# A change to a kernel

A Trainium2 kernel in raw Bass. Each change is traced through the code before it is run; then its result is given, and at the end why.

## The inputs

From the reference program:

~~~python
D_MODEL = 1024
BATCH = 1
SEQ = 512
DEPTH = 2
N_A = DEPTH // 2
N_B = DEPTH - N_A
RET_HEADS = 4
RET_DK = D_MODEL // RET_HEADS
RET_DV = 2 * RET_DK
RET_CHUNK = 128
RET_ROT_BASE = 10000.0
NSA_HEADS = 16
NSA_GROUPS = 4
NSA_HD = D_MODEL // NSA_HEADS
NSA_REP = NSA_HEADS // NSA_GROUPS
L_CMP = 32
CMP_STRIDE = 16
L_SLC = 64
N_SELECT = 16
WINDOW = 512
CMP_HIDDEN = 4 * NSA_HD
Q_BLOCK = 128
ROPE_THETA = 500000.0
ROPE_DIMS = NSA_HD // 4
D_FF = -(-(8 * D_MODEL) // (3 * 256)) * 256
EPS = 1e-6
NEG = -1e30
BIG = 1e9
kernel_name = 'yoco_retnet_nsa_hybrid'
_drawn_inputs = setup_inputs
def setup_inputs(seed: int = 0) -> dict:
    key = jax.random.key(seed)
    ks = jax.random.split(key, 20)
    f32 = jnp.float32
    ret_in = 2 * RET_HEADS * RET_DK + 2 * RET_HEADS * RET_DV
    nsa_in = NSA_HEADS * NSA_HD + 3 * NSA_HEADS
    def w(k, shape, fan_in):
        return jax.random.normal(k, shape, f32) * (fan_in ** -0.5)
    def gain(k, shape):
        return 1.0 + 0.05 * jax.random.normal(k, shape, f32)
    return {
        'x': jax.random.normal(ks[0], (BATCH, SEQ, D_MODEL), f32),
        'norms': gain(ks[1], (DEPTH, 4, D_MODEL)),
        'ret_w_in': w(ks[2], (N_A, D_MODEL, ret_in), D_MODEL),
        'ret_gn': gain(ks[3], (N_A, RET_HEADS * RET_DV)),
        'ret_w_out': w(ks[4], (N_A, RET_HEADS * RET_DV, D_MODEL), RET_HEADS * RET_DV),
        'nsa_w_in': w(ks[5], (N_B, D_MODEL, nsa_in), D_MODEL),
        'nsa_w_out': w(ks[6], (N_B, NSA_HEADS * NSA_HD, D_MODEL), NSA_HEADS * NSA_HD),
        'kv_norm': gain(ks[7], (D_MODEL,)),
        'w_kv': w(ks[8], (D_MODEL, 6 * NSA_GROUPS * NSA_HD), D_MODEL),
        'cmp_pos_k': 0.1 * jax.random.normal(ks[9], (L_CMP, NSA_HD), f32),
        'cmp_pos_v': 0.1 * jax.random.normal(ks[10], (L_CMP, NSA_HD), f32),
        'cmp_w1_k': w(ks[11], (L_CMP * NSA_HD, CMP_HIDDEN), L_CMP * NSA_HD),
        'cmp_w2_k': w(ks[12], (CMP_HIDDEN, NSA_HD), CMP_HIDDEN),
        'cmp_w1_v': w(ks[13], (L_CMP * NSA_HD, CMP_HIDDEN), L_CMP * NSA_HD),
        'cmp_w2_v': w(ks[14], (CMP_HIDDEN, NSA_HD), CMP_HIDDEN),
        'ffn_w_in': w(ks[15], (DEPTH, D_MODEL, 2 * D_FF), D_MODEL),
        'ffn_w_out': w(ks[16], (DEPTH, D_FF, D_MODEL), D_FF),
    }
def setup_inputs(seed=0):
    import zlib
    import numpy as np
    out = dict(_drawn_inputs(seed))
    spreads = {}
    factors = {'cmp_pos_k': 4.803}
    for name, (base, spread) in spreads.items():
        noise = np.random.default_rng([zlib.crc32(name.encode()), seed]).standard_normal(out[name].shape)
        drawn = base * np.exp(spread * noise) if base else spread * noise
        out[name] = __import__('jax').numpy.asarray(drawn.astype(out[name].dtype))
    for name, factor in factors.items():
        out[name] = (out[name] * factor).astype(out[name].dtype)
    return out
~~~

## The kernel

This version passes the check below. Parts that the changes do not touch are left out, as marked.

~~~python
from contextlib import ExitStack
import numpy as np
import concourse.bass as bass
from concourse import mybir
F32 = mybir.dt.float32
F32R = mybir.dt.float32r
BF16 = mybir.dt.bfloat16
ALU = mybir.AluOpType
ACT = mybir.ActivationFunctionType
AX = mybir.AxisListType
P = 128
D = 1024
T = 512
TT = T // P
KD = D // P
W = 512
RH, DK, DV = 4, 256, 512
NH, NG, REP, HD = 16, 4, 4, 64
FF = 2816
FJ = FF // 256
KF = FF // P
NCMP = 31
CB = 32
LP = 16
ROT = 8
EPS = 1e-6
NEG = -1e30
RAW = 8
RING = 4
U_RET = 0
U_RO = U_RET + RH * 3 * KD
U_FI = [U_RO + 2 * 16, 0]
U_FO = [U_FI[0] + FJ * KD, 0]
U_KV = U_FO[0] + 2 * KF
U_Q0 = U_KV + 3 * KD
U_CMP = U_Q0 + KD
U_Q1 = U_CMP + LP
U_NO = U_Q1 + KD
U_FI[1] = U_NO + 2 * KD
U_FO[1] = U_FI[1] + FJ * KD
U_END = U_FO[1] + 2 * KF
SET_A, SET_B = 0, 4
# ... lines 43 to 72 left out
def lay_out_columns(norms, kv_norm, ret_gn, cmp_pos_k, cmp_pos_v):
    rows = [norms[0, 0], norms[0, 2], norms[1, 0], norms[1, 2], kv_norm, ret_gn[0]]
    cols = [r.reshape(-1, P).T for r in rows]
    cols += [p.reshape(LP, P).T for p in (cmp_pos_k, cmp_pos_v)]
    return np.ascontiguousarray(np.concatenate(cols, axis=1))
def yoco_kernel(nc, x, norms, ret_w_in, ret_w_out, nsa_w_in, nsa_w_out, w_kv,
                cmp_w1_k, cmp_w2_k, cmp_w1_v, cmp_w2_v, ffn_w_in, ffn_w_out, feature_columns,
                c_ret, c_decay, c_causal, c_small, out):
    with ExitStack() as ctx:
        def sb(name, shape, dt=F32, stack=ctx):
            return stack.enter_context(nc.sbuf_tensor(name, shape, dt))
        def sem(name):
            return ctx.enter_context(nc.semaphore(name))
# ... lines 86 to 89 left out
        work = sb("work", [P, 8, W])
# ... lines 91 to 100 left out
        base = sb("base", [P, 4, TT])
# ... lines 102 to 126 left out
            mv = sb("mv", [P, TT, 2], F32, s)
            gvar = sb("gvar", [P, 3, TT], F32, s)
        with ExitStack() as s:
            yT = sb("yT", [P, 2, 16, T], F32R, s)
        with ExitStack() as s:
            hT_f = sb("hT_f", [P, 2, KD, T], F32R, s)
            aT = sb("aT", [P, 2, KF, T], F32R, s)
        with ExitStack() as s:
            kvT = sb("kvT", [P, 2, KD, T], F32R, s)
# ... lines 136 to 156 left out
            blank = s.enter_context(nc.sbuf_tensor("over_cT", [P, 8 * T], F32))
# ... lines 158 to 167 left out
            oT = sb("oT", [P, 2, KD, T], F32R, s)
# ... lines 169 to 177 left out
        o_acc = normed_v
        ps = ctx.enter_context(nc.psum_tensor("ps", [P, 8, W], F32))
        names = """consts_in tables_in gain_in nsa_in w_hi w_lo w_used
            norm_sq norm_std norm_rstd normed hT_psum hT_hi hT_lo
            tile_out post_sq post_base post_std post_rstd post_gain x_ready masks casts
            rot_prod rot_sum qk_hi qk_lo v_hi v_lo s_full s_dec s_hi s_lo
            g_silu o_full o_bn o_mv o_var o_std o_rstd o_cent y_done yT_psum yT_hi yT_lo
            ff_silu ff_a ff_hi ff_lo
            kv_v kv_k rope_prod rope_done kd_hi kd_lo gw_hi gw_lo gate_full gate_done
            tp_full tp_act tp_dve shifted b_hi b_lo q_copied qs_hi qs_lo
            gate_sig gate_T_full hid_done hid_T_full hid_k_done rep_zero rep_done ckz_zero ckz_done cT_full cT_act cT_dve ck_full ck_hi ck_lo cv_full cv_done
            cs_full cs_masked cs_max cs_sub cs_exp cs_sum cs_inv cs_some cs_coef cs_tp cs_pT cs_pv o_cmp
            sc_full max_done exp_done pt_full pt_act pt_dve pv_done l_inv a_coef a_scaled a_pair o_added
            oT_psum oT_hi oT_lo stored""".split()
        S = {n: sem(n) for n in names}
# ... lines 193 to 195 left out
        T_LAG, V_LAG = 3, 5
        def by_act(n):
            return n % 3 == 0
        def copies(n, act_copies):
            return sum(by_act(m) == act_copies for m in range(n + 1))
        def plus(c, it, per):
            return c if it is None else c + it * per
        @block.sync
        def _(sp):
            def load(u, src, it=None, per=0, cols=1):
                if u >= RAW or it is not None:
                    sp.wait_ge(S["w_lo"], plus(u - RAW + 1, it, per))
                dst = raw[:, u % RAW, :]
                if cols > 1:
                    dst = dst.rearrange("p (c n) -> p c n", c=cols)
                sp.dma_start(dst, src).then_inc(raw_in[u % RAW], 16)
            ret = ret_w_in[0].rearrange("(k p) n -> p k n", p=P)
            ret_qk = ret[:, :, 0:2 * RH * DK].rearrange("p k (c n) -> p k c n", c=2)
            def head_loads(h, it):
                for k in range(KD):
                    load(k, ret_qk[:, k, :, bass.ds(h * DK, DK)], it, 24, cols=2)
                for part in range(2):
                    col = 2 * RH * DK + part * RH * DV
                    for k in range(KD):
                        load(KD * (part + 1) + k, ret[:, k, bass.ds(h * DV + col, DV)], it, 24)
# ... lines 221 to 225 left out
            def out_loads(u0, w, tiles):
                v = w.rearrange("(k p) n -> p k n", p=P)
                for half in range(2):
                    for k in range(tiles):
                        load(u0 + half * tiles + k, v[:, k, half * W:(half + 1) * W])
            out_loads(U_RO, ret_w_out[0], 16)
            def ffn_loads(layer):
                v = ffn_w_in[layer].rearrange("(k p) (c n) -> p k c n", p=P, c=2)
                u0 = U_FI[layer]
                with sp.Fori(0, FJ) as b:
                    for k in range(KD):
                        load(u0 + k, v[:, k, :, bass.ds(b * 256, 256)], b, KD, cols=2)
                out_loads(U_FO[layer], ffn_w_out[layer], KF)
# ... lines 239 to 260 left out
            def gain_load(i):
                layer, n = i // 2, 1 + 2 * (i % 2)
                pool.dma_start(gain_row[:], norms[layer, n:n + 1, :].broadcast_to([P, D])).then_inc(S["gain_in"], 16)
            gain_load(0)
            pool.wait_ge(S["consts_in"], 32)
            nc.gpsimd.tensor_copy(ident_b[:], ident).then_inc(S["y_done"], 1)
# ... lines 267 to 304 left out
                nc.gpsimd.tensor_tensor(o, o, otmp[:, 0, :], ALU.add).then_inc(S["o_added"], 1)
# ... lines 306 to 308 left out
        def _(act):
            A = nc.scalar.activation
            def hi(u, it=None, per=0):
                act.wait_ge(raw_in[u % RAW], plus(16 * (u // RAW + 1), it, 16 * (per // RAW)))
                if u >= RING:
                    act.wait_ge(S["w_used"], plus(u - 3, it, per))
                A(whi[:, u % RING, :], raw[:, u % RAW, :], ACT.Copy).then_inc(S["w_hi"], 1)
            def x_squares(j, t):
                A(normed_v[:, t, :], xs[:, t, :], ACT.Square, scale=D ** -0.5, accum_out=means[:, j, t:t + 1]
                  ).then_inc(S["norm_sq"], 1)
                act.wait_ge(S["norm_sq"], 4 * j + t + 1)
                A(std[:, j, t:t + 1], means[:, j, t:t + 1], ACT.Sqrt, bias=eps[:, 0:1]).then_inc(S["norm_std"], 1)
            def hT_hi(j, dests):
                if j == 0:
                    act.wait_ge(S["consts_in"], 32)
                for k in range(KD):
                    act.wait_ge(S["hT_psum"], 8 * j + k + 1)
                    for dst, gain in dests:
                        ins = A(dst[:, 0, k, :], ps[:, SET_B + k % 4, :], ACT.Copy,
                                scale=gains[:, gain, k:k + 1])
                    ins.then_inc(S["hT_hi"], 1)
            def half_square(i, half, t):
                A(normed_v[:, t, half * W:(half + 1) * W], ps[:, (SET_B, SET_A)[half] + t, :], ACT.Square,
                  scale=D ** -0.5, accum_out=halves[:, i, half, t:t + 1]).then_inc(S["post_sq"], 1)
            def out_phase(i, u0, tiles, before=None):
# ... lines 334 to 342 left out
                for t in range(TT + 1):
                    if t < TT:
                        if t < TT - 1:
                            act.wait_ge(S["tile_out"], 3 * i + t + 1)
                        else:
                            act.wait_ge(S["w_used"], u0 + 2 * tiles)
                        half_square(i, 1, t)
                        act.wait_ge(S["post_sq"], 8 * i + 5 + t)
# ... lines 351 to 370 left out
            with act.Fori(0, 2) as it:
                for p in range(2):
                    u0 = 24 * p
                    xb, yb = (SET_A, SET_B) if p == 0 else (SET_B, SET_A)
                    def n4(c):
                        return it * 8 + (4 * p + c)
                    for n in range(4, 12):
                        hi(u0 + n, it, 48)
                    for m in range(4):
                        act.wait_ge(S["rot_sum"], n4(m + 1))
                        A(qk_r[:, 0, m // 2, m % 2, :], work[:, 4 * (m // 2) + 2 * (m % 2), :], ACT.Copy
                          ).then_inc(S["qk_hi"], 1)
                    for n in range(12, 20):
                        hi(u0 + n, it, 48)
                    act.wait_ge(S["w_used"], it * 48 + (u0 + 16))
                    for t in range(TT):
                        A(v_r[:, 0, t, :], ps[:, yb + t, :], ACT.Copy).then_inc(S["v_hi"], 1)
                    at_col = 0
                    for j in range(TT):
                        w = T - j * P
                        act.wait_ge(S["s_dec"], n4(j + 1))
                        A(dec_r[:, 0, at_col:at_col + w], work[:, j, 0:w], ACT.Copy).then_inc(S["s_hi"], 1)
                        at_col += w
                    for n in range(20, 28):
                        hi(u0 + n, it, 48)
                    act.wait_ge(S["w_used"], it * 48 + (u0 + 24))
                    act.wait_ge(S["y_done"], n4(1))
                    for t in range(TT):
                        A(gate_r[:, t, :], ps[:, yb + t, :], ACT.Silu).then_inc(S["g_silu"], 1)
                    act.wait_ge(S["o_var"], it * 2 + (p + 1))
                    A(gvar[:, 1, :], gvar[:, 0, :], ACT.Sqrt).then_inc(S["o_std"], 1)
            def yT_hi(k):
                act.wait_ge(S["yT_psum"], k + 1)
                A(yT[:, 0, k, :], ps[:, SET_A + k % 4, :], ACT.Copy, scale=ret_gain[:, k:k + 1]
                  ).then_inc(S["yT_hi"], 1)
            for k in range(4):
                yT_hi(k)
            out_phase(0, U_RO, 16, yT_hi)
            def ffn(layer):
                hT_hi(1 + 2 * layer, [(hT_f, 1 + 2 * layer)])
                f0 = FJ * layer
                u0 = U_FI[layer]
                def job(b, par, first=False, it=None):
                    bank = SET_A if par % 2 == 0 else SET_B
                    q = par % 2
                    for n in range(4, 12):
                        hi(u0 + 8 * b + n, it, 16)
                    act.wait_ge(S["w_used"], plus(u0 + 8 * b + 8, it, 16))
                    if not first:
                        act.wait_ge(S["ff_a"], plus(2 * (f0 + b - 1), it, 4))
                    for f in range(2):
                        A(work[:, 2 * q + f, :], ps[:, bank + f, :], ACT.Silu).then_inc(S["ff_silu"], 1)
                    for f in range(2):
                        act.wait_ge(S["ff_a"], plus(2 * (f0 + b) + f + 1, it, 4))
                        if it is None:
                            dst = aT[:, 0, 2 * b + f, :]
                        else:
                            dst = aT[:, 0, bass.ds(it * 4 + (2 * b + f), 1), :]
                        A(dst, work[:, 4 + 2 * q + f, :] if it is None else work[:, 4 + 2 * q + f:5 + 2 * q + f, :],
                          ACT.Copy).then_inc(S["ff_hi"], 1)
                job(0, 0, True)
                job(1, 1, True)
                with act.Fori(0, 4) as it:
                    job(2, 0, it=it)
                    job(3, 1, it=it)
                job(10, 0)
                nc.scalar.preload_act_table(ACT.Sqrt)
                out_phase(1 + 2 * layer, U_FO[layer], KF)
            ffn(0)
            hT_hi(2, [(kvT, 4), (hT_n, 2)])
            def v_copies(c):
                bank = (SET_A, SET_B, SET_A)[c]
                act.wait_ge(S["w_used"], U_KV + KD * (c + 1))
                for t in range(TT):
                    dst = v_tok0[:, t, 256:512] if c == 0 else v_all[:, c - 1, t, :]
                    A(dst, ps[:, bank + t, 256:512], ACT.Copy).then_inc(S["kv_v"], 1)
            def tp_dst(m):
                if m < 8:
                    return cT[0:HD, m, :], HD
                if m < 24:
                    c, g, part = (m - 8) // 8, (m - 8) % 8 // 2, m % 2
                    return kT2[:, c, g, part, :], P
                return qT2[:, m - 24, :], P
            def tp_items(lo_m, hi_m):
                for m in range(lo_m, hi_m):
                    if m % 2 == 1:
                        dst, n = tp_dst(m)
                        act.wait_ge(S["tp_full"], m + 1)
                        A(dst, ps[0:n, (SET_A if m < 8 else SET_B) + m % 4, :], ACT.Copy).then_inc(S["tp_act"], 1)
            for n in range(4, 12):
                hi(U_KV + n)
            v_copies(0)
            for n in range(12, 16):
                hi(U_KV + n)
            for n in range(16, 20):
                hi(U_KV + n)
            v_copies(1)
            tp_items(0, 8)
            act.wait_ge(S["nsa_in"], 16 * 4)
            A(gwhi[:], gw[:], ACT.Copy).then_inc(S["gw_hi"], 1)
            for n in range(20, 28):
                hi(U_KV + n)
            v_copies(2)
            act.wait_ge(S["shifted"], 16)
            for n in range(8):
                hi(U_Q0 + 4 + n)
                for m in range(4 * n, 4 * n + 4):
                    kv_i, lp = divmod(m, LP)
                    A(bT[:, 0, kv_i, lp, :].rearrange("p (g n) -> p g n", g=NG),
                      cT[:, kv_i * 4:kv_i * 4 + 4, 2 * lp:2 * lp + 481:16], ACT.Identity,
                      bias=pos_sb[:, kv_i, lp:lp + 1]).then_inc(S["b_hi"], 1)
            def q_copies(j, bank):
                act.wait_ge(S["w_used"], (U_Q0, U_Q1)[j] + KD)
                for t in range(TT):
                    A(q_tok[:, j, t, :], ps[:, bank + t, :], ACT.Copy, scale=HD ** -0.5).then_inc(S["q_copied"], 1)
            def qs_hi(j):
                act.wait_ge(S["rope_done"], 2 * (4 + j))
                for t in range(TT):
                    A(qs[:, t, :, 0, :], q_tok[:, j, t, :].rearrange("p (h d) -> p h d", h=8), ACT.Copy
                      ).then_inc(S["qs_hi"], 1)
# ... lines 491 to 496 left out
            for n in range(16):
                hi(U_CMP + 4 + n)
                if n < 8:
                    c, t = divmod(n, TT)
                    act.wait_ge(S["rope_done"], 2 * (c + 2))
                    A(kd[:, c, t, :, 0, :].rearrange("p g (u d) -> p g u d", u=2),
                      k_tok[:, c, t, :].rearrange("p (g d) -> p g d", g=NG).unsqueeze(2)
                      .broadcast_to([P, NG, 2, HD]), ACT.Copy).then_inc(S["kd_hi"], 1)
                if n == 8:
                    qs_hi(0)
# ... lines 507 to 532 left out
            def p_copy(n):
                w = (n // 32 + 1) * P
                act.wait_ge(S["pt_full"], n + 1)
                if n >= 4:
                    act.wait_ge(S["pv_done"], n - 3)
                A(probT[:, n % 4, 0:w], ps[:, 4 + n % 2, 0:w], ACT.Copy).then_inc(S["pt_act"], 1)
# ... lines 539 to 550 left out
            def oT_hi(k):
                act.wait_ge(S["oT_psum"], k + 1)
                A(oT[:, 0, k, :], ps[:, SET_A + k % 4, :], ACT.Copy).then_inc(S["oT_hi"], 1)
# ... lines 554 to 559 left out
        def _(dve):
            V = nc.vector
            def lo(u, it=None, per=0):
                dve.wait_ge(S["w_hi"], plus(u + 1, it, per))
                V.tensor_tensor(wlo[:, u % RING, :], raw[:, u % RAW, :], whi[:, u % RING, :].bitcast(F32),
                                ALU.subtract).then_inc(S["w_lo"], 1)
            def normalise(j, t):
                dve.wait_ge(S["norm_std"], 4 * j + t + 1)
                V.reciprocal(rstd[:, j, t:t + 1], std[:, j, t:t + 1]).then_inc(S["norm_rstd"], 1)
                dve.wait_ge(S["norm_rstd"], 4 * j + t + 1)
                V.tensor_scalar(normed_v[:, t, :], xs[:, t, :], rstd[:, j, t:t + 1], None, ALU.mult
                                ).then_inc(S["normed"], 1)
            def hT_lo(j, dests):
                for k in range(KD):
                    dve.wait_ge(S["hT_hi"], 8 * j + k + 1)
                    for dst, gain in dests:
                        ins = V.scalar_tensor_tensor(
                            out=dst[:, 1, k, :], in0=ps[:, SET_B + k % 4, :], scalar=gains[:, gain, k:k + 1],
                            in1=dst[:, 0, k, :].bitcast(F32), op0=ALU.mult, op1=ALU.subtract)
                    ins.then_inc(S["hT_lo"], 1)
            def gained(i, half, t):
                V.tensor_tensor(normed_v[:, t, half * W:(half + 1) * W], ps[:, (SET_B, SET_A)[half] + t, :],
                                gain_row[:, half * W:(half + 1) * W], ALU.mult).then_inc(S["post_gain"], 1)
# ... lines 583 to 617 left out
            dve.wait_ge(S["tables_in"], 48)
            V.tensor_copy(causal_b[:], causal).then_inc(S["o_cent"], 1)
            with dve.Fori(0, 2) as it:
                for p in range(2):
                    u0 = 24 * p
                    xb, yb = (SET_A, SET_B) if p == 0 else (SET_B, SET_A)
                    def n4(c):
                        return it * 8 + (4 * p + c)
                    def n1(c=1):
                        return it * 2 + (p + c)
                    for n in range(4, 12):
                        lo(u0 + n, it, 48)
                    dve.wait_ge(S["w_used"], it * 48 + (u0 + 8))
                    dve.wait_ge(S["y_done"], n4(1))
                    for m in range(2):
                        a, b = ps[:, xb + 2 * m, :], ps[:, xb + 2 * m + 1, :]
                        for n, (src, f) in enumerate(((a, 0), (b, 1), (a, 1), (b, 0))):
                            V.tensor_tensor(work[:, 4 * m + n, :], src, rot_tab[:, f, :], ALU.mult
                                            ).then_inc(S["rot_prod"], 1)
                        dve.wait_ge(S["rot_prod"], it * 16 + (8 * p + 4 * m + 4))
                        V.tensor_tensor(work[:, 4 * m, :], work[:, 4 * m, :], work[:, 4 * m + 1, :], ALU.subtract
                                        ).then_inc(S["rot_sum"], 1)
                        V.tensor_tensor(work[:, 4 * m + 2, :], work[:, 4 * m + 2, :], work[:, 4 * m + 3, :],
                                        ALU.add).then_inc(S["rot_sum"], 1)
                    for m in range(4):
                        dve.wait_ge(S["qk_hi"], n4(m + 1))
                        V.tensor_tensor(qk_r[:, 1, m // 2, m % 2, :], work[:, 4 * (m // 2) + 2 * (m % 2), :],
                                        qk_r[:, 0, m // 2, m % 2, :].bitcast(F32), ALU.subtract
                                        ).then_inc(S["qk_lo"], 1)
                    for n in range(12, 20):
                        lo(u0 + n, it, 48)
                    for t in range(TT):
                        dve.wait_ge(S["v_hi"], n4(t + 1))
                        V.tensor_tensor(v_r[:, 1, t, :], ps[:, yb + t, :], v_r[:, 0, t, :].bitcast(F32),
                                        ALU.subtract).then_inc(S["v_lo"], 1)
                    dve.wait_ge(S["s_full"], n1())
# ... lines 654 to 659 left out
                    for j in range(TT):
                        w = T - j * P
                        dve.wait_ge(S["s_hi"], n4(j + 1))
                        V.tensor_tensor(dec_r[:, 1, at_col:at_col + w], work[:, j, 0:w],
                                        dec_r[:, 0, at_col:at_col + w].bitcast(F32), ALU.subtract
                                        ).then_inc(S["s_lo"], 1)
                        at_col += w
                    for n in range(20, 28):
                        lo(u0 + n, it, 48)
                    dve.wait_ge(S["o_full"], n1())
                    for t in range(TT):
                        V.bn_stats(bn[:, t, :], ps[:, xb + t, :]).then_inc(S["o_bn"], 1)
                    for t in range(TT):
                        dve.wait_ge(S["o_bn"], n4(t + 1))
                        dve.nop(nofuse=True)
                        V.bn_aggr(mv[:, t, :], bn[:, t, :]).then_inc(S["o_mv"], 1)
                    dve.wait_ge(S["o_mv"], n4(TT))
                    V.tensor_scalar(gvar[:, 0, :], mv[:, :, 1], EPS, None, ALU.add).then_inc(S["o_var"], 1)
                    dve.wait_ge(S["o_std"], n1())
                    V.reciprocal(gvar[:, 2, :], gvar[:, 1, :]).then_inc(S["o_rstd"], 1)
                    dve.wait_ge(S["o_rstd"], n1())
                    for t in range(TT):
                        V.tensor_scalar(work[:, 4 + t, :], ps[:, xb + t, :], mv[:, t, 0:1], gvar[:, 2, t:t + 1],
                                        ALU.subtract, ALU.mult).then_inc(S["o_cent"], 1)
            def yT_lo(k):
                dve.wait_ge(S["yT_hi"], k + 1)
                V.scalar_tensor_tensor(out=yT[:, 1, k, :], in0=ps[:, SET_A + k % 4, :],
                                       scalar=ret_gain[:, k:k + 1], in1=yT[:, 0, k, :].bitcast(F32),
                                       op0=ALU.mult, op1=ALU.subtract).then_inc(S["yT_lo"], 1)
            for k in range(4):
                yT_lo(k)
            out_phase(0, U_RO, 16, yT_lo)
            def ffn(layer):
                u0 = U_FI[layer]
                hT_lo(1 + 2 * layer, [(hT_f, 1 + 2 * layer)])
                f0 = FJ * layer
                def job(b, par, it=None):
                    bank = SET_A if par % 2 == 0 else SET_B
                    q = par % 2
                    for n in range(4, 12):
                        lo(u0 + 8 * b + n, it, 16)
                    for f in range(2):
                        dve.wait_ge(S["ff_silu"], plus(2 * (f0 + b) + f + 1, it, 4))
                        V.tensor_tensor(work[:, 4 + 2 * q + f, :], ps[:, bank + 2 + f, :], work[:, 2 * q + f, :],
                                        ALU.mult).then_inc(S["ff_a"], 1)
                    for f in range(2):
                        dve.wait_ge(S["ff_hi"], plus(2 * (f0 + b) + f + 1, it, 4))
                        if it is None:
                            a_hi, a_lo, src = aT[:, 0, 2 * b + f, :], aT[:, 1, 2 * b + f, :], work[:, 4 + 2 * q + f, :]
                        else:
                            k = bass.ds(it * 4 + (2 * b + f), 1)
                            a_hi, a_lo, src = aT[:, 0, k, :], aT[:, 1, k, :], work[:, 4 + 2 * q + f:5 + 2 * q + f, :]
                        V.tensor_tensor(a_lo, src, a_hi.bitcast(F32), ALU.subtract).then_inc(S["ff_lo"], 1)
                job(0, 0)
                job(1, 1)
                with dve.Fori(0, 4) as it:
                    job(2, 0, it)
                    job(3, 1, it)
                job(10, 0)
                out_phase(1 + 2 * layer, U_FO[layer], KF)
            ffn(0)
            hT_lo(2, [(kvT, 4), (hT_n, 2)])
            def rope(buf, heads, r):
                v = buf.rearrange("p t (h d) -> p t h d", d=HD)
                a, b = v[:, :, :, 0:ROT], v[:, :, :, ROT:2 * ROT]
                cos = rope_tab[:, 0].unsqueeze(2).broadcast_to([P, TT, heads, ROT])
                sin = rope_tab[:, 1].unsqueeze(2).broadcast_to([P, TT, heads, ROT])
                t = [rope_t[:, n, 0:TT * heads * ROT].rearrange("p (t h e) -> p t h e", t=TT, h=heads)
                     for n in range(4)]
                for n, (src, f) in enumerate(((a, cos), (b, sin), (a, sin), (b, cos))):
                    V.tensor_tensor(t[n], src, f, ALU.mult).then_inc(S["rope_prod"], 1)
                dve.wait_ge(S["rope_prod"], 4 * (r + 1))
                V.tensor_tensor(a, t[0], t[1], ALU.subtract).then_inc(S["rope_done"], 1)
                V.tensor_tensor(b, t[2], t[3], ALU.add).then_inc(S["rope_done"], 1)
            def kv_job(c):
                bank = (SET_A, SET_B, SET_A)[c]
                dst = v_tok0[:, :, 0:256] if c == 0 else k_tok[:, c - 1]
                for t in range(TT):
                    dve.wait_ge(S["kv_v"], 4 * c + t + 1)
                    V.tensor_copy(dst[:, t, :], ps[:, bank + t, 0:256]).then_inc(S["kv_k"], 1)
                dve.wait_ge(S["kv_k"], 4 * (c + 1))
                rope(dst, NG, c)
            def tp_items(lo_m, hi_m):
                for m in range(lo_m, hi_m):
                    if m % 2 == 0:
                        if m < 8:
                            dst, n = cT[0:HD, m, :], HD
                        elif m < 24:
                            dst, n = kT2[:, (m - 8) // 8, (m - 8) % 8 // 2, 0, :], P
                        else:
                            dst, n = qT2[:, m - 24, :], P
                        dve.wait_ge(S["tp_full"], m + 1)
                        V.tensor_copy(dst, ps[0:n, (SET_A if m < 8 else SET_B) + m % 4, :]).then_inc(S["tp_dve"], 1)
            for n in range(4, 12):
                lo(U_KV + n)
            kv_job(0)
            for n in range(12, 20):
                lo(U_KV + n)
            kv_job(1)
            tp_items(0, 8)
            dve.wait_ge(S["gw_hi"], 1)
            V.tensor_tensor(gwlo[:], gw[:], gwhi[:].bitcast(F32), ALU.subtract).then_inc(S["gw_lo"], 1)
            for n in range(20, 28):
                lo(U_KV + n)
            kv_job(2)
            for n in range(8):
# ... lines 766 to 775 left out
            def qs_lo(j):
                for t in range(TT):
                    dve.wait_ge(S["qs_hi"], 4 * j + t + 1)
                    V.tensor_tensor(qs[:, t, :, 1, :], q_tok[:, j, t, :].rearrange("p (h d) -> p h d", h=8),
                                    qs[:, t, :, 0, :].bitcast(F32), ALU.subtract).then_inc(S["qs_lo"], 1)
# ... lines 781 to 852 left out
            def p_copy(n):
                w = (n // 32 + 1) * P
                dve.wait_ge(S["pt_full"], n + 1)
                if n >= 4:
                    dve.wait_ge(S["pv_done"], n - 3)
                V.tensor_copy(probT[:, n % 4, 0:w], ps[:, 4 + n % 2, 0:w]).then_inc(S["pt_dve"], 1)
# ... lines 859 to 886 left out
            def oT_lo(k):
                dve.wait_ge(S["oT_hi"], k + 1)
                V.tensor_tensor(oT[:, 1, k, :], ps[:, SET_A + k % 4, :], oT[:, 0, k, :].bitcast(F32),
                                ALU.subtract).then_inc(S["oT_lo"], 1)
# ... lines 891 to 895 left out
        def _(pe):
            M = nc.tensor.matmul
            def unit(u, it=None, per=0):
                pe.wait_ge(S["w_lo"], plus(u + 1, it, per))
            def rows(bank, h, k, u, t, start, stop):
                r = u % RING
                a_hi, a_lo = h[:, 0, k, t * P:(t + 1) * P], h[:, 1, k, t * P:(t + 1) * P]
                M(ps[:, bank + t, :], a_hi, whi[:, r, :], start=start, stop=False)
                M(ps[:, bank + t, :], a_hi, wlo[:, r, :], start=False, stop=False)
                return M(ps[:, bank + t, :], a_lo, whi[:, r, :], start=False, stop=stop)
            def by_token(bank, h, k, u, start, stop):
                for t in range(TT):
                    last = rows(bank, h, k, u, t, start, stop)
                last.then_inc(S["w_used"], 1)
            def by_feature(bank, h, k, u, start, stop):
                r = u % RING
                for f in range(4):
                    c = slice(f * P, (f + 1) * P)
                    M(ps[:, bank + f, :], whi[:, r, c], h[:, 0, k, :], start=start, stop=False)
                    M(ps[:, bank + f, :], whi[:, r, c], h[:, 1, k, :], start=False, stop=False)
                    last = M(ps[:, bank + f, :], wlo[:, r, c], h[:, 0, k, :], start=False, stop=stop)
                last.then_inc(S["w_used"], 1)
            def job(kind, bank, h, u0, it=None, per=0, parts=None):
                for k in range(KD):
                    unit(u0 + k, it, per)
                    if parts is not None:
                        pe.wait_ge(S["hT_lo"], parts + k + 1)
                    kind(bank, h, k, u0 + k, k == 0, k == KD - 1)
            def h_tile(k, t):
                return nc.tensor.transpose(ps[:, SET_B + k % 4, t * P:(t + 1) * P],
                                           normed_v[:, t, k * P:(k + 1) * P], ident)
            def pre_norm(j):
                if j == 0:
                    pe.wait_ge(S["consts_in"], 32)
                for t in range(TT):
                    pe.wait_ge(S["normed"], 4 * j + t + 1)
                    for k in range(4):
                        last = h_tile(k, t)
                        if t == TT - 1:
                            last.then_inc(S["hT_psum"], 1)
                for k in range(4, KD):
                    pe.wait_ge(S["hT_lo"], 8 * j + k - 3)
                    for t in range(TT):
                        last = h_tile(k, t)
                    last.then_inc(S["hT_psum"], 1)
            def turn(src, k, name):
                for t in range(TT):
                    last = nc.tensor.transpose(ps[:, SET_A + k % 4, t * P:(t + 1) * P],
                                               src[:, t, k * P:(k + 1) * P], ident)
                last.then_inc(S[name + "_psum"], 1)
            def out_proj(h, u0, tiles, name, base, src=None):
                for half in range(2):
                    bank = (SET_B, SET_A)[half]
                    for k in range(tiles - 4 * half):
                        u = u0 + half * tiles + k
                        unit(u)
                        if half == 0:
                            pe.wait_ge(S[name + "_lo"], base + k + 1)
                        elif k == 0:
                            pe.wait_ge(S[name + "_lo"], base + tiles)
                        by_token(bank, h, k, u, k == 0, k == tiles - 1)
                        if src is not None and half == 0 and k + 4 < tiles:
                            turn(src, k + 4, name)
                unit(u0 + 2 * tiles - 1)
                for t in range(TT):
                    for k in range(tiles - 4, tiles):
                        last = rows(SET_A, h, k, u0 + tiles + k, t, k == 0, k == tiles - 1)
                        if t == TT - 1:
                            last.then_inc(S["w_used"], 1)
                    if t < TT - 1:
                        last.then_inc(S["tile_out"], 1)
            pre_norm(0)
            with pe.Fori(0, 2) as it:
                for p in range(2):
                    u0 = 24 * p
                    xb, yb = (SET_A, SET_B) if p == 0 else (SET_B, SET_A)
                    def n4(c):
                        return it * 8 + (4 * p + c)
                    if p == 1:
                        pe.wait_ge(S["g_silu"], n4(0))
                    job(by_feature, xb, hT_r, u0, it, 48, parts=0)
                    pe.wait_ge(S["o_cent"], n4(1))
                    job(by_token, yb, hT_r, u0 + 8, it, 48)
                    pe.wait_ge(S["qk_lo"], n4(4))
                    for j in range(TT):
                        for n, (a, b) in enumerate(((0, 0), (0, 1), (1, 0))):
# ... lines 982 to 985 left out
                    last.then_inc(S["s_full"], 1)
                    pe.wait_ge(S["v_lo"], n4(4))
                    job(by_token, yb, hT_r, u0 + 16, it, 48)
                    pe.wait_ge(S["s_lo"], n4(4))
                    for i in range(TT):
                        for j in range(i + 1):
                            c0 = j * T - P * (j * (j - 1) // 2) + (i - j) * P
                            for n, (a, b) in enumerate(((0, 0), (0, 1), (1, 0))):
                                last = M(ps[:, xb + i, :], dec_r[:, a, c0:c0 + P], v_r[:, b, j, :],
                                         start=(j == 0 and n == 0), stop=(j == i and n == 2))
                    last.then_inc(S["o_full"], 1)
                pe.wait_ge(S["g_silu"], it * 8 + 8)
            pe.wait_ge(S["y_done"], 13)
            for k in range(4):
                turn(y, k, "yT")
            pe.wait_ge(S["o_cent"], 17)
            pe.wait_ge(S["y_done"], 17)
            out_proj(yT, U_RO, 16, "yT", 0, y)
            def ffn(layer):
                j = 1 + 2 * layer
                pre_norm(j)
                u0, f0 = U_FI[layer], FJ * layer
                job(by_feature, SET_A, hT_f, u0, parts=8 * j)
                job(by_feature, SET_B, hT_f, u0 + 8)
                with pe.Fori(0, 4) as it:
                    for q in range(2):
                        pe.wait_ge(S["ff_a"], it * 4 + 2 * (f0 + q + 1))
                        job(by_feature, (SET_A, SET_B)[q], hT_f, u0 + 16 + 8 * q, it, 16)
                pe.wait_ge(S["ff_a"], 2 * (f0 + 9))
                job(by_feature, SET_A, hT_f, u0 + 80)
                pe.wait_ge(S["ff_a"], 2 * (f0 + 10))
                out_proj(aT, U_FO[layer], KF, "ff", KF * layer)
            ffn(0)
            pre_norm(2)
            job(by_token, SET_A, kvT, U_KV, parts=16)
            job(by_token, SET_B, kvT, U_KV + 8)
            def items(lo_m, hi_m):
                for m in range(lo_m, hi_m):
                    if m - 4 >= lo_m:
                        pe.wait_ge(S["tp_act" if m % 2 else "tp_dve"], (m - 4) // 2 + 1)
                    for t in range(TT):
                        if m < 8:
                            src, n = v_tok0[:, t, (m // 4) * 256 + (m % 4) * HD:][:, 0:HD], HD
                        elif m < 24:
                            src, n = kd[:, (m - 8) // 8, t, (m - 8) % 8 // 2, m % 2, :].bitcast(F32), P
                        else:
                            src, n = qs[:, t, (m - 24) % 8].rearrange("p a d -> p (a d)").bitcast(F32), P
                        last = nc.tensor.transpose(ps[0:n, (SET_A if m < 8 else SET_B) + m % 4, t * P:(t + 1) * P],
                                                   src, ident)
                    last.then_inc(S["tp_full"], 1)
# ... lines 1036 to 1138 left out
            def where(n):
                ig, u = divmod(n, 8)
                i, g = divmod(ig, NG)
                return i, g, u // REP, u % REP, ig, u
            def scores(n):
                i, g, b, r, ig, u = where(n)
                w = (i + 1) * P
                if n >= 4:
                    pe.wait_ge(S["exp_done"], n - 3)
                q = qT2[:, g * REP + r, i * P:(i + 1) * P]
                M(ps[:, n % 4, 0:w], q, kT2[:, b, g, 0, 0:w], start=True, stop=False)
                M(ps[:, n % 4, 0:w], q, kT2[:, b, g, 1, 0:w], start=False, stop=False)
                M(ps[:, n % 4, w - P:w], ident_b[:], causal_b[:], start=False, stop=True).then_inc(S["sc_full"], 1)
            def copied(n):
                pe.wait_ge(S["pt_act" if by_act(n) else "pt_dve"], copies(n, by_act(n)))
            def turn_probs(n):
                pe.wait_ge(S["exp_done"], n + 1)
                if n >= 2:
                    copied(n - 2)
                for j in range(n // 32 + 1):
                    last = nc.tensor.transpose(ps[:, 4 + n % 2, j * P:(j + 1) * P], prob[:, n % 4, j * P:(j + 1) * P],
                                               ident)
                last.then_inc(S["pt_full"], 1)
            def values(n):
                i, g, b, r, ig, u = where(n)
                copied(n)
                if u == 0 and ig >= 2:
                    pe.wait_ge(S["a_scaled"], ig - 1)
                for j in range(i + 1):
                    last = M(ps[:, 6 + ig % 2, u * HD:(u + 1) * HD], probT[:, n % 4, j * P:(j + 1) * P],
                             v_all[:, b, j, g * HD:(g + 1) * HD], start=(j == 0), stop=(j == i))
                last.then_inc(S["pv_done"], 1)
# ... lines 1171 to 1174 left out
                if n < 128:
                    scores(n)
                if T_LAG <= n < 128 + T_LAG:
                    turn_probs(n - T_LAG)
                if n >= V_LAG:
                    values(n - V_LAG)
            pe.wait_ge(S["o_added"], TT * NG)
            for k in range(4):
                turn(o_acc, k, "oT")
            out_proj(oT, U_NO, KD, "oT", 0, o_acc)
            ffn(1)
_INS = ['x', 'norms', 'ret_w_in', 'ret_w_out', 'nsa_w_in', 'nsa_w_out', 'w_kv', 'cmp_w1_k', 'cmp_w2_k', 'cmp_w1_v', 'cmp_w2_v', 'ffn_w_in', 'ffn_w_out']
_OUTS = [((1, T, D), 'float32')]
def kernel(**inputs):
    import numpy as _np
    import concourse.bacc as _bacc
# ... lines 1191 to 1198 left out
    for name, a in feeds:
        arrays[f"in_{name}_dram"] = a
        args.append(nc.dram_tensor(f"in_{name}_dram", a.shape, _mybir.dt.from_np(a.dtype), kind="ExternalInput").ap())
    for i, (shape, dtype) in enumerate(_OUTS):
        dt = _mybir.dt.from_np(_np.dtype(dtype))
        args.append(nc.dram_tensor(f"out_{i}_dram", shape, dt, kind="ExternalOutput").ap())
# ... lines 1205 to 1209 left out
~~~

## The check

Each version is built for the chip and then run in the instruction-level simulator with its race detector on. The run must end, and the outputs must be finite and agree with the reference within bounds. A version can fail by a data race, a semaphore race, a deadlock, NaN or inf, wrong values, a read of memory that it has not written, or a refusal by the build. The simulator fills memory that was never written with NaN and refuses most reads of bytes that still belong to an earlier tile. The race detector takes semaphore waits and drains, with what follows from them, as order. Queue order serves between TensorE's matmuls and transposes, except in the row-tile case below; on another engine it does not order a compute instruction's write after an earlier compute instruction's read, whatever the distance. It also counts as data races, when nothing orders them, two engines on one PSUM bank and 32-partition quadrant, reads included; two matmuls from different row tiles of one tiling mode into one bank and quadrant; and two Pool instructions in which different Q7 cores both read or both write the same 16 partitions, the cores being counted from each operand's start partition. A wait on an engine's compute instruction covers its earlier compute instructions. Most reads of SBUF or PSUM bytes last written under another tensor's name are refused, padding included.

## Change 1, to the kernel above

~~~diff
--- before.py
+++ after.py
@@ -181,7 +181,7 @@
             norm_sq norm_std norm_rstd normed hT_psum hT_hi hT_lo
             tile_out post_sq post_base post_std post_rstd post_gain x_ready masks casts
             rot_prod rot_sum qk_hi qk_lo v_hi v_lo s_full s_dec s_hi s_lo
-            g_silu o_full o_bn o_mv o_var o_std o_rstd o_cent y_done yT_psum yT_hi yT_lo
+            g_silu o_full o_copied o_bn o_mv o_var o_std o_rstd o_cent y_done yT_psum yT_hi yT_lo
             ff_silu ff_a ff_hi ff_lo
             kv_v kv_k rope_prod rope_done kd_hi kd_lo gw_hi gw_lo gate_full gate_done
             tp_full tp_act tp_dve shifted b_hi b_lo q_copied qs_hi qs_lo
@@ -377,10 +377,12 @@
                     for n in range(4, 12):
                         hi(u0 + n, it, 48)
                     for m in range(4):
+                        if m == 2:
+                            hi(u0 + 12, it, 48)
                         act.wait_ge(S["rot_sum"], n4(m + 1))
                         A(qk_r[:, 0, m // 2, m % 2, :], work[:, 4 * (m // 2) + 2 * (m % 2), :], ACT.Copy
                           ).then_inc(S["qk_hi"], 1)
-                    for n in range(12, 20):
+                    for n in range(13, 20):
                         hi(u0 + n, it, 48)
                     act.wait_ge(S["w_used"], it * 48 + (u0 + 16))
                     for t in range(TT):
@@ -397,6 +399,9 @@
                     act.wait_ge(S["y_done"], n4(1))
                     for t in range(TT):
                         A(gate_r[:, t, :], ps[:, yb + t, :], ACT.Silu).then_inc(S["g_silu"], 1)
+                    act.wait_ge(S["o_full"], it * 2 + (p + 1))
+                    for t in range(TT):
+                        A(work[:, 4 + t, :], ps[:, xb + t, :], ACT.Copy).then_inc(S["o_copied"], 1)
                     act.wait_ge(S["o_var"], it * 2 + (p + 1))
                     A(gvar[:, 1, :], gvar[:, 0, :], ACT.Sqrt).then_inc(S["o_std"], 1)
             def yT_hi(k):
@@ -464,8 +469,8 @@
                 hi(U_KV + n)
             for n in range(16, 20):
                 hi(U_KV + n)
+            tp_items(0, 8)
             v_copies(1)
-            tp_items(0, 8)
             act.wait_ge(S["nsa_in"], 16 * 4)
             A(gwhi[:], gw[:], ACT.Copy).then_inc(S["gw_hi"], 1)
             for n in range(20, 28):
@@ -639,12 +644,15 @@
                                         ).then_inc(S["rot_sum"], 1)
                         V.tensor_tensor(work[:, 4 * m + 2, :], work[:, 4 * m + 2, :], work[:, 4 * m + 3, :],
                                         ALU.add).then_inc(S["rot_sum"], 1)
+                        if m == 0:
+                            lo(u0 + 12, it, 48)
+                    lo(u0 + 13, it, 48)
                     for m in range(4):
                         dve.wait_ge(S["qk_hi"], n4(m + 1))
                         V.tensor_tensor(qk_r[:, 1, m // 2, m % 2, :], work[:, 4 * (m // 2) + 2 * (m % 2), :],
                                         qk_r[:, 0, m // 2, m % 2, :].bitcast(F32), ALU.subtract
                                         ).then_inc(S["qk_lo"], 1)
-                    for n in range(12, 20):
+                    for n in range(14, 20):
                         lo(u0 + n, it, 48)
                     for t in range(TT):
                         dve.wait_ge(S["v_hi"], n4(t + 1))
@@ -679,7 +687,8 @@
                     V.reciprocal(gvar[:, 2, :], gvar[:, 1, :]).then_inc(S["o_rstd"], 1)
                     dve.wait_ge(S["o_rstd"], n1())
                     for t in range(TT):
-                        V.tensor_scalar(work[:, 4 + t, :], ps[:, xb + t, :], mv[:, t, 0:1], gvar[:, 2, t:t + 1],
+                        dve.wait_ge(S["o_copied"], n4(t + 1))
+                        V.tensor_scalar(work[:, 4 + t, :], work[:, 4 + t, :], mv[:, t, 0:1], gvar[:, 2, t:t + 1],
                                         ALU.subtract, ALU.mult).then_inc(S["o_cent"], 1)
             def yT_lo(k):
                 dve.wait_ge(S["yT_hi"], k + 1)
@@ -755,8 +764,8 @@
             kv_job(0)
             for n in range(12, 20):
                 lo(U_KV + n)
+            tp_items(0, 8)
             kv_job(1)
-            tp_items(0, 8)
             dve.wait_ge(S["gw_hi"], 1)
             V.tensor_tensor(gwlo[:], gw[:], gwhi[:].bitcast(F32), ALU.subtract).then_inc(S["gw_lo"], 1)
             for n in range(20, 28):
@@ -915,15 +924,22 @@
                     M(ps[:, bank + f, :], whi[:, r, c], h[:, 1, k, :], start=False, stop=False)
                     last = M(ps[:, bank + f, :], wlo[:, r, c], h[:, 0, k, :], start=False, stop=stop)
                 last.then_inc(S["w_used"], 1)
-            def job(kind, bank, h, u0, it=None, per=0, parts=None):
+            def job(kind, bank, h, u0, it=None, per=0, parts=None, norm=None):
                 for k in range(KD):
                     unit(u0 + k, it, per)
                     if parts is not None:
                         pe.wait_ge(S["hT_lo"], parts + k + 1)
                     kind(bank, h, k, u0 + k, k == 0, k == KD - 1)
+                    if norm is not None and k + 4 < KD:
+                        h_rest(norm, k + 4)
             def h_tile(k, t):
                 return nc.tensor.transpose(ps[:, SET_B + k % 4, t * P:(t + 1) * P],
                                            normed_v[:, t, k * P:(k + 1) * P], ident)
+            def h_rest(j, k):
+                pe.wait_ge(S["hT_lo"], 8 * j + k - 3)
+                for t in range(TT):
+                    last = h_tile(k, t)
+                last.then_inc(S["hT_psum"], 1)
             def pre_norm(j):
                 if j == 0:
                     pe.wait_ge(S["consts_in"], 32)
@@ -933,17 +949,12 @@
                         last = h_tile(k, t)
                         if t == TT - 1:
                             last.then_inc(S["hT_psum"], 1)
-                for k in range(4, KD):
-                    pe.wait_ge(S["hT_lo"], 8 * j + k - 3)
-                    for t in range(TT):
-                        last = h_tile(k, t)
-                    last.then_inc(S["hT_psum"], 1)
             def turn(src, k, name):
                 for t in range(TT):
                     last = nc.tensor.transpose(ps[:, SET_A + k % 4, t * P:(t + 1) * P],
                                                src[:, t, k * P:(k + 1) * P], ident)
                 last.then_inc(S[name + "_psum"], 1)
-            def out_proj(h, u0, tiles, name, base, src=None):
+            def out_proj(h, u0, tiles, name, base, src=None, late=None):
                 for half in range(2):
                     bank = (SET_B, SET_A)[half]
                     for k in range(tiles - 4 * half):
@@ -955,16 +966,21 @@
                             pe.wait_ge(S[name + "_lo"], base + tiles)
                         by_token(bank, h, k, u, k == 0, k == tiles - 1)
                         if src is not None and half == 0 and k + 4 < tiles:
+                            if k == late[1]:
+                                pe.wait_ge(late[0], late[2])
                             turn(src, k + 4, name)
-                unit(u0 + 2 * tiles - 1)
                 for t in range(TT):
                     for k in range(tiles - 4, tiles):
+                        if t == 0:
+                            unit(u0 + tiles + k)
                         last = rows(SET_A, h, k, u0 + tiles + k, t, k == 0, k == tiles - 1)
                         if t == TT - 1:
                             last.then_inc(S["w_used"], 1)
                     if t < TT - 1:
                         last.then_inc(S["tile_out"], 1)
             pre_norm(0)
+            for k in range(4, KD):
+                h_rest(0, k)
             with pe.Fori(0, 2) as it:
                 for p in range(2):
                     u0 = 24 * p
@@ -998,14 +1014,15 @@
             pe.wait_ge(S["y_done"], 13)
             for k in range(4):
                 turn(y, k, "yT")
-            pe.wait_ge(S["o_cent"], 17)
-            pe.wait_ge(S["y_done"], 17)
-            out_proj(yT, U_RO, 16, "yT", 0, y)
+            pe.wait_ge(S["o_copied"], 16)
+            pe.wait_ge(S["o_bn"], 16)
+            out_proj(yT, U_RO, 16, "yT", 0, y, (S["y_done"], 8, 17))
             def ffn(layer):
                 j = 1 + 2 * layer
                 pre_norm(j)
                 u0, f0 = U_FI[layer], FJ * layer
-                job(by_feature, SET_A, hT_f, u0, parts=8 * j)
+                job(by_feature, SET_A, hT_f, u0, parts=8 * j, norm=j)
+                pe.wait_ge(S["hT_lo"], 8 * j + 8)
                 job(by_feature, SET_B, hT_f, u0 + 8)
                 with pe.Fori(0, 4) as it:
                     for q in range(2):
@@ -1017,7 +1034,8 @@
                 out_proj(aT, U_FO[layer], KF, "ff", KF * layer)
             ffn(0)
             pre_norm(2)
-            job(by_token, SET_A, kvT, U_KV, parts=16)
+            job(by_token, SET_A, kvT, U_KV, parts=16, norm=2)
+            pe.wait_ge(S["hT_lo"], 24)
             job(by_token, SET_B, kvT, U_KV + 8)
             def items(lo_m, hi_m):
                 for m in range(lo_m, hi_m):
@@ -1178,10 +1196,11 @@
                     turn_probs(n - T_LAG)
                 if n >= V_LAG:
                     values(n - V_LAG)
-            pe.wait_ge(S["o_added"], TT * NG)
+            pe.wait_ge(S["o_added"], TT * NG - 2)
             for k in range(4):
                 turn(o_acc, k, "oT")
-            out_proj(oT, U_NO, KD, "oT", 0, o_acc)
+            pe.wait_ge(S["a_scaled"], TT * NG)
+            out_proj(oT, U_NO, KD, "oT", 0, o_acc, (S["o_added"], 2, TT * NG))
             ffn(1)
 _INS = ['x', 'norms', 'ret_w_in', 'ret_w_out', 'nsa_w_in', 'nsa_w_out', 'w_kv', 'cmp_w1_k', 'cmp_w2_k', 'cmp_w1_v', 'cmp_w2_v', 'ffn_w_in', 'ffn_w_out']
 _OUTS = [((1, T, D), 'float32')]
~~~

### Trace

1. The diff, hunk by hunk.
- Names: adds semaphore `o_copied`.
- ACT retention head: `hi(u0 + 12)` moves between the second and third `qk_hi` copies, and the later loop starts at 13.
- ACT retention tail: waits `o_full`, then four copies `ps[:, xb + t, :]` to `work[:, 4 + t, :]`, incrementing `o_copied`.
- ACT and DVE KV part: `tp_items(0, 8)` goes ahead of `v_copies(1)` and `kv_job(1)`.
- DVE retention head: `lo(u0 + 12)` follows the m = 0 rotation, `lo(u0 + 13)` follows m = 1, and the later loop starts at 14.
- DVE centring: waits `o_copied` and reads `work[:, 4 + t, :]` in place of PSUM.
- PE: `h_rest` is split out of `pre_norm` and interleaved in `job` through `norm`. `out_proj` gains `late`, and its tail waits per unit.
- PE: before the first `out_proj`, waits become `o_copied` 16 and `o_bn` 16, with `y_done` 17 later. Waits on `hT_lo` are added before the SET_B jobs. `o_added` drops to 14, with `a_scaled` 16 and a later `o_added` 16.

2. Can the moved conversions deadlock? Take head 0, u0 = 0. DVE finishes m = 0 with `rot_sum` 2. ACT needs `rot_sum` 1 and 2, then `hi(12)` waits `w_used` 9. PE gives 9 after unit 8, which needs `w_lo` 9 (from the 4..11 loop) and `o_cent` 1 (from the `causal_b` copy). DVE `lo(12)` waits `w_hi` 13 and gets it. DVE m = 1 then gives `rot_sum` 4. ACT does m = 2 and 3, then `hi(13)` waits `w_used` 10, from unit 9 with `w_lo` 10. `lo(13)` waits `w_hi` 14, reachable. For it = 1, p = 1 the same chain sits 72 units higher, and `o_cent` 13 comes from head 2. Slot 12 % 4 = 0 was last read by unit 8, which `w_used` 9 covers. This closes.

3. Are the bytes `work[:, 4 + t, :]` free when ACT writes them? Earlier users in the head are the rotation (4..7), ACT's `qk_hi` reads of 4 and 6, and DVE's `qk_lo` reads. DVE waits `qk_hi` and later increments `s_lo`; PE waits `s_lo` `n4(4)` before the matmuls that increment `o_full`; ACT waits `o_full`. That chain covers all three, ACT's own reads included. The previous head's use ends with `y_done`, for which ACT waits at `n4(1)`: 1, 5, 9, 13. The Pool lines that read it are left out, but this is the same count DVE uses before overwriting `work`. The bytes are in order.

4. Is the PSUM side of the new copy in order? Writer: PE fills `ps[:, xb + i, :]` and increments `o_full`. Both sides wait for it, so the data is complete. Now list the readers after it, head 0, xb = 0:
- ACT: `act.wait_ge(S["o_full"], it * 2 + (p + 1))`, value 1, then reads banks 0, 1, 2, 3.
- DVE: `dve.wait_ge(S["o_full"], n1())`, value 1, then `V.bn_stats(bn[:, t, :], ps[:, xb + t, :])` on banks 0, 1, 2, 3.
Both cover all 128 partitions, hence all four quadrants of each bank.

5. Does anything order those two streams? Search for an edge from `bn_stats` to ACT's copy: ACT's waits in front are `w_used` u0 + 24 = 24, `y_done` 1 and `o_full` 1. `w_used` 24 rests on `w_lo` up to 24, and DVE's `lo` calls come before `bn_stats`, so no `o_bn` is implied. `y_done` 1 is older. ACT's wait on `o_var` comes after the copies. Search the other way: DVE waits `o_full` only; `o_copied` is waited for after `bn_stats`, `bn_aggr` and the reciprocal. The left-out DVE lines 654 to 659 stand before `bn_stats`, whose increment ACT would have to see, so they cannot supply a wait in ACT for it. They also cannot order `bn_stats` after copies that need `o_full`: PE's `o_full` needs `s_lo`, which DVE gives after those lines. No edge exists in either direction.

6. Does reading against reading matter? The Trainium skill's PSUM page says ScalarE and VectorE reads of one bank and quadrant at once raise `PSUM_COLLISION` and mostly return wrong data, reads against reads included. The check counts such a pair as a data race. Before the change ACT did not read xb here. The pair repeats for heads 1 to 3: xb = 4..7 for p = 1, with `o_full` 2 and so on. Neighbouring passing code shows the discipline: `kv_job` waits `kv_v` before reading the bank ACT read. This is a fault.

7. Bank reuse by PE: SET_A after head 0 is yb for p = 1, behind `o_cent` 5, and each `o_cent` follows its `o_copied` and all the `bn_stats`. Before `out_proj`, half 0 writes SET_B, head 3's xb; `o_copied` 16 and `o_bn` 16 cover both readers. `turn(y, k)` in SET_A is behind `g_silu` 16. `y_done` 13 covers columns 0..1535, tiles 0..11, and turn 12 at k = 8 waits 17. Clean.

8. `h_rest` in `job`: at k = 0 tile 4 waits `hT_lo` 8j + 1, at k = 3 tile 7 waits 8j + 4. Units 0..3 are already converted, since ACT and DVE start the job at n = 4, so no cycle appears. The SET_B job waits `hT_lo` 8j + 8, covering the last readers of banks 4..7.

9. `out_proj` tail: `unit(u0 + tiles + k)` for the last four k ends at u0 + 2 * tiles - 1, the old wait. `late[1]` is evaluated only when `src` is given. Both calls with `src` pass a tuple.

10. `o_added` 14 means groups ig 0..13, so i = 3 has g = 0, 1, and tiles 0..3 are ready. `turn` 4 at k = 0 reads g = 2, ig = 14, which needs 15, but the printed wait for 16 is at k = 2. `a_scaled` 16 stands before it. Whether DVE's sixteenth `a_scaled` waits for `o_added` 15 lies in left-out lines, so this stays undecided.

11. KV reorder: ACT and DVE both take `tp_items` first, on SET_A banks, and the `v_copies(1)`/`kv_job(1)` pair still meets through `kv_v`. PE's order between those is left out; nothing printed breaks it.

12. Weighing: the SET_A read pair in head 0 is the first and is unordered on every schedule: ACT's four copies and DVE's four `bn_stats`, both released by `o_full` 1. No deadlock or illegal operand precedes it. The step 10 doubt comes much later and would also be a race. The forecast is a data race, of the PSUM bank kind.

Verdict before the run: it fails with a data race (chance of passing: 4 in 100).

### Result

The version failed with a data race.

~~~text
PsumBankConflict: PSUM bank conflict (core 0): Activation READ(ps) and the earlier DVE READ(ps) both use PSUM bank 0, partitions 0-31, and nothing orders them: the earlier instruction is DVE instruction #75 and engine Activation is only synchronized with DVE instructions through #70.
Prior Instruction I-3604 : DVE BNStats wait:S[o_full]>=R[DVE_tmp_3550] out=[dt.float32@bn_set:[[24, 128], [1, 6]]] in=[dt.float32@ps_set:[[4096, 128], [1, 512]]]  update:S[o_bn]++1
Current Instruction I-1234 : ACT Activation wait:S[o_full]>=R[Activation_tmp_1231] out=[dt.float32@work_set+2048:[[4096, 128], [1, 512]]] in=[dt.float32@ps_set:[[4096, 128], [1, 512]], 0, 1, 0] func=ActivationFunctionType.Copy  update:S[o_copied]++1
~~~

## Trying a fix

Step 5 of the trace found this. DVE #75 is a `bn_stats` and the Activation is the `o_copied` copy, both reading bank 0. ACT is synchronised with DVE only through #70. A repair needs one order per bank, in all heads, and `o_bn` at `n4(t + 1)` before each copy supplies it.

~~~diff
--- before.py
+++ after.py
@@ -402,4 +402,5 @@
                     act.wait_ge(S["o_full"], it * 2 + (p + 1))
                     for t in range(TT):
+                        act.wait_ge(S["o_bn"], n4(t + 1))
                         A(work[:, 4 + t, :], ps[:, xb + t, :], ACT.Copy).then_inc(S["o_copied"], 1)
                     act.wait_ge(S["o_var"], it * 2 + (p + 1))
~~~

Each copy now follows the statistics read of its own bank, and DVE reads `xb` no more in that head. The counts fit: `o_bn` rises by 4 per head to 16. No cycle appears, since `bn_stats` needs nothing that ACT gives after its gate work. The risks left are step 10's `o_added` 15 for turns 4 and 5, and `yT` being written earlier over retention buffers whose layout is left out. Neither is decided by printed lines, so a pass is likelier. Chance of passing: 84 in 100.

The patched version passed the check.

The pass confirms that `o_bn` at `n4(t + 1)` orders the two reads of each bank in all four heads; the patched version was not run on a chip. The patch cures the fault. It gives up the overlap of both reads on one bank: DVE may still take bank t + 1 while ACT copies bank t. ACT's `o_full` wait and PE's `o_bn` 16 are now redundant. The forecast's doubts about `o_added` and `yT` rested on left-out lines.

## Why change 1 failed

The rule that decides the case is in the check's text: two engines on one PSUM bank and quadrant conflict where nothing orders them, reads included. Before the change DVE alone read xb at this point, since `bn_stats` and the centring ran on one engine.

A chip could be harmed too: the Trainium skill's PSUM page measures ScalarE and VectorE reads of one bank and quadrant raising `PSUM_COLLISION`, with mostly wrong data when they overlap. This kernel on a chip: not run.

The trace in hindsight. The forecast before the first run was right. Step 5 decided it, by finding that ACT's waits reach DVE only through `w_lo` 24 and that DVE waits for `o_copied` after `bn_stats`; step 6 supplied the rule that reads count.

Step 10 left `o_added` 14 undecided: tile 4 belongs to ig 14 and needs 15, while the wait for 16 comes at k = 2. The patched version keeps those lines and passes, so the check found no race there; which lines give the order is left out. Steps 3 and 11 also leaned on left-out Pool and PE lines, and the pass found no fault there either.

To carry over. When a change gives a second engine a read of a PSUM bank, look for an order between it and the first engine's reads and writes of that bank and quadrant; a shared wait on the writing matmul releases both readers and does not order one against the other.
